# Software-pipelining the vector engine's S5 block loop: rotation tables, CP matrices, and the state pass split into helpers, with the next block prepared during the current one

A Trainium2 kernel in raw Bass, reviewed for correctness before it was run.

## The reference

~~~python
import math
import jax
import jax.numpy as jnp
from jax import lax
import numpy as np
D_MODEL = 1024
BATCH = 1
SEQ = 512
DEPTH = 2
N_HEADS = 8
Q_LORA = 256
KV_LORA = 128
QK_NOPE = 64
QK_ROPE = 32
QK_DIM = QK_NOPE + QK_ROPE
V_DIM = 64
ATTN_WIDTH = N_HEADS * V_DIM
ROPE_THETA = 10000.0
Q_BLOCK = 128
D_SSM = 512
GROUP_CH = 16
N_GROUPS = D_SSM // GROUP_CH
STATE = 64
DT_MIN = 0.001
DT_MAX = 0.1
D_FF = ((8 * D_MODEL + 3 * 256 - 1) // (3 * 256)) * 256
IN_COLS = Q_LORA + KV_LORA + QK_ROPE + D_SSM + 2 * D_MODEL
EPS = 1e-6
kernel_name = "mla_s5_gated_hybrid_encoder"
def _rmsnorm(x, g):
    xf = x.astype(jnp.float32)
    y = xf * lax.rsqrt(jnp.mean(xf * xf, axis=-1, keepdims=True) + EPS)
    return (y * g.astype(jnp.float32)).astype(x.dtype)
def _rope(x, cos, sin):
    half = x.shape[-1] // 2
    x1, x2 = x[..., :half], x[..., half:]
    c = cos[None, :, None, :].astype(x.dtype)
    s = sin[None, :, None, :].astype(x.dtype)
    return jnp.concatenate([x1 * c - x2 * s, x2 * c + x1 * s], axis=-1)
def _mla(cq, ckv, k_rope, cos, sin, q_lat_g, w_uq, kv_lat_g, w_uk, w_uv, q_norm_g, k_norm_g):
    bsz, seq, _ = cq.shape
    cq = _rmsnorm(cq, q_lat_g)
    ckv = _rmsnorm(ckv, kv_lat_g)
    q = (cq @ w_uq).reshape(bsz, seq, N_HEADS, QK_DIM)
    k_nope = (ckv @ w_uk).reshape(bsz, seq, N_HEADS, QK_NOPE)
    v = (ckv @ w_uv).reshape(bsz, seq, N_HEADS, V_DIM)
    k_r = jnp.broadcast_to(k_rope[:, :, None, :], (bsz, seq, N_HEADS, QK_ROPE))
    k = jnp.concatenate([k_nope, k_r], axis=-1)
    q = _rmsnorm(q, q_norm_g)
    k = _rmsnorm(k, k_norm_g)
    q = jnp.concatenate([q[..., :QK_NOPE], _rope(q[..., QK_NOPE:], cos, sin)], axis=-1)
    k = jnp.concatenate([k[..., :QK_NOPE], _rope(k[..., QK_NOPE:], cos, sin)], axis=-1)
    scale = 1.0 / math.sqrt(QK_DIM)
    n_blk = seq // Q_BLOCK
    qb = q.reshape(bsz, n_blk, Q_BLOCK, N_HEADS, QK_DIM).transpose(1, 0, 2, 3, 4)
    def attend(qi):
        s = jnp.einsum('bqhd,bkhd->bhqk', qi, k, preferred_element_type=jnp.float32) * scale
        p = jax.nn.softmax(s, axis=-1)
        return jnp.einsum('bhqk,bkhv->bqhv', p.astype(v.dtype), v)
    o = lax.map(attend, qb)
    return o.transpose(1, 0, 2, 3, 4).reshape(bsz, seq, ATTN_WIDTH)
def _scan_combine(left, right):
    a1, b1 = left
    a2, b2 = right
    return a1 * a2, a2 * b1 + b2
def _s5_bidir(u, lam_re, lam_im, log_dt, b_re, b_im, c_re, c_im, d_skip):
    bsz, seq, _ = u.shape
    uf = u.astype(jnp.float32)
    ug = uf.reshape(bsz, seq, N_GROUPS, GROUP_CH).astype(jnp.complex64)
    y = d_skip.astype(jnp.float32) * uf
    for direction in range(2):
        lam = lax.complex(lam_re[direction].astype(jnp.float32), lam_im[direction].astype(jnp.float32))
        dt = jnp.exp(log_dt[direction].astype(jnp.float32))[:, None]
        lam_bar = jnp.exp(lam * dt)
        bmat = lax.complex(b_re[direction].astype(jnp.float32), b_im[direction].astype(jnp.float32))
        b_bar = ((lam_bar - 1.0) / lam)[..., None] * bmat
        bu = jnp.einsum('bsgc,gpc->bsgp', ug, b_bar)
        a = jnp.broadcast_to(lam_bar[None, None], (1, seq, N_GROUPS, STATE))
        _, states = lax.associative_scan(_scan_combine, (a, bu), reverse=(direction == 1), axis=1)
        cmat = lax.complex(c_re[direction].astype(jnp.float32), c_im[direction].astype(jnp.float32))
        y = y + jnp.real(jnp.einsum('bsgp,gcp->bsgc', states, cmat)).reshape(bsz, seq, D_SSM)
    return y.astype(u.dtype)
def _swiglu(x, w_gate, w_up, w_down):
    return (jax.nn.silu(x @ w_gate) * (x @ w_up)) @ w_down
def setup_inputs(seed: int = 0) -> dict:
    key = jax.random.key(seed)
    ks = jax.random.split(key, 32)
    def nrm(k, shape, fan_in):
        return jax.random.normal(k, shape, jnp.float32) * (fan_in ** -0.5)
    def gain(k, shape):
        return 1.0 + 0.02 * jax.random.normal(k, shape, jnp.float32)
    L = DEPTH
    n_idx = jnp.arange(STATE, dtype=jnp.float32)
    lam_re = -0.5 + 0.01 * jax.random.normal(ks[15], (L, 2, N_GROUPS, STATE), jnp.float32)
    lam_im = math.pi * n_idx + 0.01 * jax.random.normal(ks[16], (L, 2, N_GROUPS, STATE), jnp.float32)
    log_dt = jax.random.uniform(ks[17], (L, 2, N_GROUPS), jnp.float32,
                                minval=math.log(DT_MIN), maxval=math.log(DT_MAX))
    return {
        "x": jax.random.normal(ks[0], (BATCH, SEQ, D_MODEL), jnp.float32),
        "norm1_g": gain(ks[1], (L, D_MODEL)),
        "w_in": nrm(ks[2], (L, D_MODEL, IN_COLS), D_MODEL),
        "q_lat_g": gain(ks[3], (L, Q_LORA)),
        "w_uq": nrm(ks[4], (L, Q_LORA, N_HEADS * QK_DIM), Q_LORA),
        "kv_lat_g": gain(ks[5], (L, KV_LORA)),
        "w_uk": nrm(ks[6], (L, KV_LORA, N_HEADS * QK_NOPE), KV_LORA),
        "w_uv": nrm(ks[7], (L, KV_LORA, N_HEADS * V_DIM), KV_LORA),
        "q_norm_g": gain(ks[8], (L, QK_DIM)),
        "k_norm_g": gain(ks[9], (L, QK_DIM)),
        "w_attn_up": nrm(ks[10], (L, ATTN_WIDTH, D_MODEL), ATTN_WIDTH),
        "ssm_lam_re": lam_re,
        "ssm_lam_im": lam_im,
        "ssm_log_dt": log_dt,
        "ssm_b_re": nrm(ks[11], (L, 2, N_GROUPS, STATE, GROUP_CH), 2 * GROUP_CH),
        "ssm_b_im": nrm(ks[12], (L, 2, N_GROUPS, STATE, GROUP_CH), 2 * GROUP_CH),
        "ssm_c_re": nrm(ks[13], (L, 2, N_GROUPS, GROUP_CH, STATE), 2 * STATE),
        "ssm_c_im": nrm(ks[14], (L, 2, N_GROUPS, GROUP_CH, STATE), 2 * STATE),
        "ssm_d": jax.random.normal(ks[18], (L, D_SSM), jnp.float32),
        "w_glu": nrm(ks[19], (L, D_SSM, 2 * D_MODEL), D_SSM),
        "w_o": nrm(ks[20], (L, D_MODEL, D_MODEL), D_MODEL),
        "norm2_g": gain(ks[21], (L, D_MODEL)),
        "w_ffn_gate": nrm(ks[22], (L, D_MODEL, D_FF), D_MODEL),
        "w_ffn_up": nrm(ks[23], (L, D_MODEL, D_FF), D_MODEL),
        "w_ffn_down": nrm(ks[24], (L, D_FF, D_MODEL), D_FF),
    }
def reference(x, norm1_g, w_in, q_lat_g, w_uq, kv_lat_g, w_uk, w_uv, q_norm_g, k_norm_g,
              w_attn_up, ssm_lam_re, ssm_lam_im, ssm_log_dt, ssm_b_re, ssm_b_im, ssm_c_re,
              ssm_c_im, ssm_d, w_glu, w_o, norm2_g, w_ffn_gate, w_ffn_up, w_ffn_down):
    seq = x.shape[1]
    inv_freq = 1.0 / (ROPE_THETA ** (jnp.arange(0, QK_ROPE, 2, dtype=jnp.float32) / QK_ROPE))
    ang = jnp.arange(seq, dtype=jnp.float32)[:, None] * inv_freq[None, :]
    cos, sin = jnp.cos(ang), jnp.sin(ang)
    o1 = Q_LORA
    o2 = o1 + KV_LORA
    o3 = o2 + QK_ROPE
    o4 = o3 + D_SSM
    o5 = o4 + D_MODEL
    for l in range(DEPTH):
        xn = _rmsnorm(x, norm1_g[l])
        proj = xn @ w_in[l]
        cq, ckv, k_rope = proj[..., :o1], proj[..., o1:o2], proj[..., o2:o3]
        u = proj[..., o3:o4]
        gate_a = jax.nn.sigmoid(proj[..., o4:o5])
        gate_b = jax.nn.sigmoid(proj[..., o5:])
        attn = _mla(cq, ckv, k_rope, cos, sin, q_lat_g[l], w_uq[l], kv_lat_g[l], w_uk[l],
                    w_uv[l], q_norm_g[l], k_norm_g[l])
        branch_a = attn @ w_attn_up[l]
        y = _s5_bidir(u, ssm_lam_re[l], ssm_lam_im[l], ssm_log_dt[l], ssm_b_re[l], ssm_b_im[l],
                      ssm_c_re[l], ssm_c_im[l], ssm_d[l])
        z = jax.nn.gelu(y) @ w_glu[l]
        branch_b = z[..., :D_MODEL] * jax.nn.sigmoid(z[..., D_MODEL:])
        x = x + (gate_a * branch_a + gate_b * branch_b) @ w_o[l]
        x = x + _swiglu(_rmsnorm(x, norm2_g[l]), w_ffn_gate[l], w_ffn_up[l], w_ffn_down[l])
    return x
_drawn_inputs = setup_inputs
def setup_inputs(seed=0):
    import zlib
    import numpy as np
    out = dict(_drawn_inputs(seed))
    spreads = {}
    factors = {'norm1_g': 7.756,
     'q_lat_g': 8.0,
     'kv_lat_g': 8.0,
     'q_norm_g': 8.0,
     'k_norm_g': 8.0,
     'ssm_lam_re': 8.0,
     'ssm_b_re': 3.269,
     'ssm_b_im': 3.287,
     'ssm_c_re': 3.261,
     'ssm_c_im': 3.247,
     'norm2_g': 2.679}
    for name, (base, spread) in spreads.items():
        noise = np.random.default_rng([zlib.crc32(name.encode()), seed]).standard_normal(out[name].shape)
        drawn = base * np.exp(spread * noise) if base else spread * noise
        out[name] = jnp.asarray(drawn.astype(out[name].dtype))
    for name, factor in factors.items():
        out[name] = (out[name] * factor).astype(out[name].dtype)
    return out
~~~

## The kernel before

This version passed the check below.

Parts that the change does not touch are left out, as marked.

~~~python
from contextlib import ExitStack
import numpy as np
import concourse.bass as bass
from concourse import mybir
ALU = mybir.AluOpType
ACT = mybir.ActivationFunctionType
AX = mybir.AxisListType
F32 = mybir.dt.float32
F32R = mybir.dt.float32r
P = 128
D_MODEL, SEQ, DEPTH = 1024, 512, 2
HEADS, QK, NOPE, ROPE, VD = 8, 96, 64, 32, 64
Q_LORA, KV_LORA = 256, 128
D_SSM, GCH, STATE = 512, 16, 64
D_FF = ((8 * D_MODEL + 3 * 256 - 1) // (3 * 256)) * 256
EPS = 1e-6
THETA = 10000.0
KT = D_MODEL // P
TT = SEQ // P
QC, LC = Q_LORA // P, (Q_LORA + KV_LORA) // P
LAT = Q_LORA + KV_LORA + ROPE
HALF = ROPE // 2
PAIRS = HEADS // 2
UNITS = 2 * TT
FB = D_FF // P
CHUNK = P // GCH
NCH = SEQ // CHUNK
BLOCKS = D_SSM // P
BG = P // GCH
PG = BG // 2
C8 = PG * 2
NPW = CHUNK + 1
KW = (2 * CHUNK - 1) * GCH
HC = D_MODEL // 2
S_U, S_LAT, S_GATE, S_ATT, S_UP, S_GLU, S_WO, S_FFN, S_DOWN = 0, 4, 8, 24, 28, 32, 40, 48, 92
SLABS = 116
RING = 4
STAGES = 2
AHEAD = 3
DOWN_SLABS = 12
C32 = BLOCKS * C8
PAR = 3 * C32 + 2 * C32 * GCH
DEEP = 3
QKV = 2 * (QK + NOPE + VD)
QKC = 2 * (QK + NOPE)
GCOLS = 2 * KT + LC
SM_SCALE = 1.0 / float(np.sqrt(QK))
MAGIC = 12582912.0
TWO_PI = 2 * np.pi
PI_A, PI_B = 6.28125, 0.00193500518798828125
PI_C = TWO_PI - PI_A - PI_B
PI_IN = 3.1415925
def build(nc, xT, stream, gcols, gqk, grows, dskip, params, cmat, rope, ident_in, out):
    with ExitStack() as ctx:
        def sem(name):
            return ctx.enter_context(nc.semaphore(name))
        def sb(name, shape, dt=F32):
            return ctx.enter_context(nc.sbuf_tensor(name, shape, dt))
        X = sb("X", [P, KT, SEQ])
# ... lines 60 to 71 left out
        SS = sb("SS", [P, SEQ])
        RS = sb("RS", [P, SEQ])
# ... lines 74 to 81 left out
        KD = sb("KD", [GCH, BG * GCH])
        KR = sb("KR", [P, TT, ROPE])
# ... lines 84 to 87 left out
        ARENA = 109 * 1024
        ctx.enter_context(nc.sbuf_tensor("arena", [P, ARENA // 4 + 8], F32))
# ... lines 90 to 99 left out
        XGB = KT * SEQ * 4 * 2
# ... lines 101 to 113 left out
        LZ = r.take("LZ", [P, TT, LAT])
        U = r.take("U", [P, BG, NCH])
        Call = r.take("Call", [P, BLOCKS, 2, C8 * GCH])
        rot = r.take("rot", [P, 3, C32])
        pwc = r.take("pwc", [P, 2, C32, NPW])
        pwi = r.take("pwi", [P, 2, C32, CHUNK])
        BB = r.take("BB", [P, 2, C32, GCH])
        BBb = r.take("BBb", [P, 2, C8, GCH])
        tmpp = r.take("tmpp", [P, 2, C8 // 2, P])
        BPI = r.take("BPI", [P, 2, C8, P])
        work_at = r.at
        work = r.take("work", [P, 2, C8 * NPW * GCH])
        in_at = r.at
        InT = r.take("InT", [P, 2, C8, P])
        CP = r.take("CP", [P, 2, C8, NPW * GCH])
        TR = r.take("TR", [P, 2, C8, NCH])
        decay = r.take("decay", [P, C8, NCH])
        S = r.take("S", [P, 2, C8, NCH])
        Toep = r.take("Toep", [P, BG, P])
        Kf = Region(work_at).take("Kf", [GCH, BG, KW])
        r2 = Region(in_at)
        RV = r2.take("RV", [P, 2, C8 * NCH])
        RT = r2.take("RT", [P, 2, C8 * NCH])
# ... lines 137 to 142 left out
        uT = Region(r.at - BG * P * 4).take("uT", [P, CHUNK, NCH])
        r2 = Region(r.at - BG * P * 4 - C8 * NCH * 8 - C8 * NCH * 12)
        lsq = r2.take("lsq", [P, TT, LAT])
        ssm_end = r.at
# ... lines 147 to 151 left out
        QW = r.take("QW", [P, TT, 2, QK])
        KW_ = r.take("KW_", [P, TT, 2, QK])
# ... lines 154 to 177 left out
        u_scr = nc.dram_tensor("u_scr", [BLOCKS, CHUNK, P, NCH], F32).ap()
        y_scr = nc.dram_tensor("y_scr", [BLOCKS, P, SEQ], F32).ap()
        ps = ctx.enter_context(nc.psum_tensor("ps", [P, 8, SEQ], F32))
# ... lines 181 to 219 left out
        k_ready = sem("k_ready")
        toep_loaded = sem("toep_loaded")
        v_ps = sem("v_ps")
        s_ready = sem("s_ready")
# ... lines 224 to 268 left out
        TURN = ((0, 0), (2, 1), (1, 6), (3, 7))
        block = ctx.enter_context(nc.Block())
        @block.sync
        def _(sp):
            for k in range(KT):
                sp.dma_start(X[:, k, :], xT[k]).then_inc(x_loaded, 16)
                if k < STAGES:
                    sp.dma_start(stage[:, k, :], stream[k]).then_inc(staged[k], 16)
            with sp.Fori(1, DEPTH * SLABS // STAGES) as i:
                for s in range(STAGES):
                    sp.wait_ge(wl_ready, STAGES * i + (s + 1 - STAGES))
# ... lines 280 to 285 left out
        def _(pool):
# ... lines 287 to 289 left out
            def remainder(n, s):
                pool.wait_ge(wh_ready, n + 1)
                pool.wait_ge(slab_done, n + 1)
                pool.tensor_tensor(wl[:, s, :], stage[:, s % STAGES, :], wh[:, s, :].bitcast(F32),
                                   ALU.subtract).then_inc(wl_ready, 1)
            with pool.Fori(0, DEPTH) as l:
                for n in range(S_GATE):
                    remainder(SLABS * l + n, n % RING)
                with pool.Fori(0, BLOCKS) as b:
                    for half in range(2):
                        if half == 0:
                            pool.wait_ge(pow_ready, l + 1)
                            pool.wait_ge(inT_ps, BLOCKS * l + b + 1)
                            pool.sem_inc(pool_entered, 1)
                        c0 = C8 // 2 * half
                        sh = [P, C8 // 2, CHUNK, GCH]
                        cols = bass.ds(C8 * b + c0, C8 // 2)
                        o = [BPI[:, r, c0:c0 + C8 // 2, :].rearrange("p c (s g) -> p c s g", g=GCH) for r in range(2)]
                        w = [pwi[:, r, cols, :][:, :, :, None].broadcast_to(sh) for r in range(2)]
                        a = [BB[:, r, cols, :][:, :, None, :].broadcast_to(sh) for r in range(2)]
                        t = [tmpp[:, r].rearrange("p c (s g) -> p c s g", g=GCH) for r in range(2)]
                        pool.tensor_tensor(o[0], a[0], w[0], ALU.mult)
# ... lines 312 to 347 left out
                v_rest(PAIRS * l)
                with pool.Fori(0, PAIRS - 1) as hp:
                    normed(PAIRS * l + hp + 1)
                    rotated()
                    v_rest(PAIRS * l + hp + 1)
                with pool.Fori(0, (SLABS - S_UP) // RING) as i:
                    for s in range(RING):
                        remainder(SLABS * l + S_UP + RING * i + s, s)
        @block.scalar
        def _(act):
# ... lines 358 to 366 left out
            act.sem_inc(y_sent, 16)
            act.sem_inc(toep_loaded, 128)
            with act.Fori(0, DEPTH) as l:
                act.wait_ge(slab_done, RING + SLABS * l)
                act.dma_start(gcol[:], gcols[l]).then_inc(gain_loaded, 16)
# ... lines 372 to 420 left out
                act.wait_ge(u_sent, 64 * l + 64)
                with act.Fori(0, BLOCKS) as b:
                    act.dma_start(U[:].rearrange("p g k -> p (g k)"),
                                  u_scr[b].rearrange("s (c g) k -> (s c) (g k)", g=BG)).then_inc(u_loaded, 16)
# ... lines 425 to 430 left out
                    for j in range(4):
                        split(l, S_GATE + AHEAD + 4 * b + j, (AHEAD + j) % RING)
                        if j == 1:
# ... lines 434 to 440 left out
                            for s in range(CHUNK):
                                at = (CHUNK - 1 - s) * GCH
                                act.dma_start(Toep[s * GCH:(s + 1) * GCH, :, :], Kf[:, :, at:at + P])\
                                   .then_inc(toep_loaded, 16)
                        if j == 3:
                            act.wait_ge(y_done, BLOCKS * l + b + 2)
# ... lines 447 to 516 left out
                turned(PAIRS * l)
                with act.Fori(0, PAIRS - 1) as hp:
                    units(hp, False)
                units(PAIRS - 1, True)
                act.wait_ge(o_ready, PAIRS * l + PAIRS + 1)
                act.wait_ge(y_sent, 16 * (BLOCKS * l + BLOCKS + 1))
                act.dma_start(yT[:].rearrange("p b s k -> p b (s k)"),
                              y_scr.rearrange("b p n -> p b n")).then_inc(y_loaded, 16)
                for j in range(4):
# ... lines 526 to 530 left out
                    act.activation(gel[:, j % 2, :].rearrange("p (k s) -> p s k", s=CHUNK), yT[:, j, :, :],
                                   ACT.Gelu_apprx_tanh).then_inc(gelu_ready, 1)
                with act.Fori(0, KT // 4) as i:
                    for j in range(4):
                        m = 4 * i + j
# ... lines 536 to 538 left out
                        act.activation(sig[:, j % 2, :], ps[:, 5 + 2 * (j % 2), :], ACT.Sigmoid).then_inc(sig_ready, 1)
                with act.Fori(0, KT // 4) as i:
                    for j in range(4):
                        m = 4 * i + j
                        split(l, S_WO + AHEAD + m, (AHEAD + j) % RING)
                        act.wait_ge(xm_ready, KT * l + m + 5)
                        act.wait_ge(x2_ready, KT * l + m + 1)
                        copy(xg2h[:, m, :], X[:, m, :], scale=gcol[:, bass.ds(m + KT, 1)])
                        act.activation(sq[:, j % 2, :], X[:, m, :], ACT.Square).then_inc(x2h_ready, 1)
                act.wait_ge(stat_ready, 2 * l + 2)
                act.activation(RS[:], ps[:, 0, :], ACT.Sqrt, bias=eps[:], scale=1.0 / D_MODEL).then_inc(rms_ready, 1)
                with act.Fori(0, FB // 2) as i:
                    for j in range(4):
                        split(l, S_FFN + AHEAD + 4 * i + j, (AHEAD + j) % RING)
                        if j % 2:
# ... lines 554 to 557 left out
                            copy(hidh[:, 2 * i + b, :], hid[:, b, :]).then_inc(hidh_ready, 1)
                with act.Fori(0, 5) as i:
                    for j in range(4):
                        split(l, S_DOWN + AHEAD + 4 * i + j, (AHEAD + j) % RING)
                split(l, SLABS - 1, RING - 1)
        @block.vector
        def _(dve):
            tt, ts, stt, cp = dve.tensor_tensor, dve.tensor_scalar, dve.scalar_tensor_tensor, dve.tensor_copy
            MUL, ADD, SUB = ALU.mult, ALU.add, ALU.subtract
# ... lines 567 to 578 left out
            with dve.Fori(0, DEPTH) as l:
# ... lines 580 to 597 left out
                dve.drain()
                ts(f(15, 2), f(15, 2), MAGIC, None, SUB)
                dve.drain()
                for c in (PI_A, PI_B, PI_C):
                    stt(f(13, 2), f(15, 2), -c, f(13, 2), MUL, ADD)
                    dve.drain()
                ts(f(3, 2), f(13, 2), PI_IN, -PI_IN, ALU.min, ALU.max)
                dve.drain()
                ts(f(5, 2), f(3, 2), -1.0, None, MUL)
                dve.drain()
                tt(f(5, 2), f(5, 2), f(3, 2), ALU.min)
                dve.drain()
                ts(f(5, 2), f(5, 2), TWO_PI / 4, None, ADD).then_inc(ang_ready, 1)
                dve.wait_ge(rms_ready, 2 * l + 1)
                dve.reciprocal(RS[:], RS[:]).then_inc(rs_ready, 1)
                dve.drain()
                for j in range(4):
                    dve.wait_ge(slab_done, RING + SLABS * l + S_U + j + 1)
                    if j:
                        dve.wait_ge(u_sent, 64 * l + 16 * j)
                    tt(uT[:].rearrange("p s k -> p k s"), ps[:, j, :].rearrange("p (k s) -> p k s", s=CHUNK),
                       RS[:].rearrange("p (k s) -> p k s", s=CHUNK), MUL).then_inc(u_taken, 1)
                    if j == 1:
                        dve.wait_ge(rcol_ps, l + 1)
                        cp(rscol[:], ps[:, 5, 0::P]).then_inc(rcol_ready, 1)
                        dve.wait_ge(trig_ready, l + 1)
                        tt(f(17), f(7), f(11), MUL)
                        tt(f(18), f(7), f(9), MUL)
                        tt(f(20), lre, lre, MUL)
                        tt(f(21), lim, lim, MUL)
                        dve.drain()
                        ts(f(19), f(17), 1.0, None, SUB)
                        tt(f(20), f(20), f(21), ADD)
                        dve.drain()
                        dve.reciprocal(f(20), f(20))
                        tt(f(22), f(19), lre, MUL)
                        tt(f(23), f(18), lim, MUL)
                        tt(f(24), f(18), lre, MUL)
                        tt(f(25), f(19), lim, MUL)
                        dve.drain()
                        tt(f(22), f(22), f(23), ADD)
                        tt(f(24), f(24), f(25), SUB)
                        dve.memset(pwr[:, 0, :, 0], 1.0)
                        dve.memset(pwr[:, 1, :, 0], 0.0)
                        cp(pwr[:, :, :, 1], f(17, 2))
                        dve.drain()
                        tt(f(22), f(22), f(20), MUL)
                        tt(f(24), f(24), f(20), MUL)
                        for m in (1, 2, 4):
                            w = [pwr[:, r, :, m:m + 1].broadcast_to([P, C32, m]) for r in range(2)]
                            a = [pwr[:, r, :, 1:m + 1] for r in range(2)]
                            o = [pwr[:, r, :, m + 1:2 * m + 1] for r in range(2)]
                            t = [work[:, r, 0:C32 * m].rearrange("p (c m) -> p c m", m=m) for r in range(2)]
                            complex_product(o, a, w, t)
                            dve.drain()
                        w = [f(22 + 2 * r)[:, :, None].broadcast_to([P, C32, GCH]) for r in range(2)]
                        t = [work[:, r, 0:C32 * GCH].rearrange("p (c g) -> p c g", g=GCH) for r in range(2)]
                        complex_product([BB[:, 0], BB[:, 1]], [Bv[:, 0], Bv[:, 1]], w, t)
                        for r in range(2):
                            cp(pwi[:, r, 0::2, :], pwr[:, r, 0::2, CHUNK - 1::-1])
                            cp(pwi[:, r, 1::2, :], pwr[:, r, 1::2, 0:CHUNK])
                            cp(pwc[:, r, 0::2, :], pwr[:, r, 0::2, :])
                            last = cp(pwc[:, r, 1::2, :], pwr[:, r, 1::2, ::-1])
                        dve.drain().then_inc(pow_ready, 1)
                dve.wait_ge(lat_rms, l + 1)
                dve.reciprocal(lst[:], lst[:])
                kr = LZ[:, :, LC * P:LAT]
                tt(kr, kr, grow[:, 1:2, :].broadcast_to([P, TT, ROPE]), MUL)
                dve.drain()
                for t in range(TT):
                    ts(LZ[:, t, 0:Q_LORA], LZ[:, t, 0:Q_LORA], lst[:, 0, t:t + 1], None, MUL)
                    ts(LZ[:, t, Q_LORA:LC * P], LZ[:, t, Q_LORA:LC * P], lst[:, 1, t:t + 1], None, MUL)
                k1_, k2_ = LZ[:, :, LC * P:LC * P + HALF], LZ[:, :, LC * P + HALF:LAT]
                cos, sin = csb[:, 0, :, :], csb[:, 1, :, :]
                for o, a, b in ((0, k1_, cos), (1, k2_, sin), (2, k2_, cos), (3, k1_, sin)):
                    tt(krt[:, o, :, :], a, b, MUL)
                dve.drain()
                tt(KR[:, :, 0:HALF], krt[:, 0, :, :], krt[:, 1, :, :], SUB)
                tt(KR[:, :, HALF:ROPE], krt[:, 2, :, :], krt[:, 3, :, :], ADD)
                for o, trig, g in ((0, cos, 0), (1, sin, 1), (2, cos, 1), (3, sin, 0)):
                    tt(ctab[:, o, :, :], trig, grow[:, 0:1, g * HALF:(g + 1) * HALF].broadcast_to([P, TT, HALF]), MUL)
                dve.drain().then_inc(latn_ready, 1)
                def gate(b, j):
                    dve.wait_ge(slab_done, RING + SLABS * l + S_GATE + 4 * b + (j + 1))
                    tt(gates[:, 4 * b + j, :], ps[:, j % 2, :], RS[:], MUL).then_inc(gate_free, 1)
                with dve.Fori(0, BLOCKS) as b:
                    cols = bass.ds(C8 * b, C8)
                    cp(TR[:, 0, :, 0], rot[:, 2, cols])
                    cp(TR[:, 1, :, 0], rot[:, 1, cols])
                    cp(decay[:], rot[:, 0, cols][:, :, None].broadcast_to([P, C8, NCH]))
                    dve.drain()
                    dve.memset(decay[:, :, 0], 0.0)
                    m = 1
                    while m < NCH:
                        w = [TR[:, r, :, m - 1:m].broadcast_to([P, C8, m]) for r in range(2)]
                        a = [TR[:, r, :, 0:m] for r in range(2)]
                        o = [TR[:, r, :, m:2 * m] for r in range(2)]
                        t = [work[:, r, 0:C8 * m].rearrange("p (c m) -> p c m", m=m) for r in range(2)]
                        if m == 1:
                            dve.wait_ge(toep_loaded, 128 * (BLOCKS * l + b + 1))
                        complex_product(o, a, w, t)
                        dve.drain()
                        m *= 2
                    sh = [P, C8, NPW, GCH]
                    o = [CP[:, r].rearrange("p c (s g) -> p c s g", g=GCH) for r in range(2)]
                    w = [pwc[:, r, cols, :][:, :, :, None].broadcast_to(sh) for r in range(2)]
                    a = [Call[:, bass.ds(b, 1), r, :].rearrange("p o (c g) -> p (o c) g", g=GCH)[:, :, None, :]
                         .broadcast_to(sh) for r in range(2)]
                    t = [work[:, r, :].rearrange("p (c s g) -> p c s g", s=NPW, g=GCH) for r in range(2)]
                    tt(t[0], a[1], w[1], MUL)
                    tt(t[1], a[1], w[0], MUL)
                    dve.wait_ge(y_done, BLOCKS * l + b + 1)
                    tt(o[0], a[0], w[0], MUL)
                    tt(o[1], a[0], w[1], MUL)
                    cp(BBb[:], BB[:, :, cols, :])
                    dve.drain()
                    c0, c1 = (CP[:, r].rearrange("p c q -> p (c q)") for r in range(2))
                    tt(c0, c0, work[:, 0, :], SUB)
                    stt(c1, c1, -1.0, work[:, 1, :], MUL, SUB).then_inc(cp_ready, 1)
                    gate(b, 0)
                    dve.drain()
                    dve.wait_ge(v_ps, BLOCKS * l + b + 1)
                    T0, T1 = (TR[:, r].rearrange("p c k -> p (c k)") for r in range(2))
                    tt(RV[:, 0, :], ps[:, 2, :], T0, MUL)
                    tt(RV[:, 1, :], ps[:, 3, :], T0, MUL)
                    tt(RT[:, 0, :], ps[:, 3, :], T1, MUL)
                    tt(RT[:, 1, :], ps[:, 2, :], T1, MUL)
                    dve.drain()
                    tt(RV[:, 0, :], RV[:, 0, :], RT[:, 0, :], ADD)
                    tt(RV[:, 1, :], RV[:, 1, :], RT[:, 1, :], SUB)
                    dve.drain()
                    dec = decay[:].rearrange("p c k -> p (c k)")
                    for r in range(2):
                        dve.tensor_tensor_scan(RT[:, r, :], dec, RV[:, r, :], 0.0, MUL, ADD)
                    dve.memset(S[:, :, 0::2, 0], 0.0)
                    dve.memset(S[:, :, 1::2, NCH - 1], 0.0)
                    dve.drain()
                    tt(RV[:, 0, :], RT[:, 0, :], T0, MUL)
                    tt(RV[:, 1, :], RT[:, 1, :], T0, MUL)
                    dve.drain()
                    tt(RT[:, 0, :], RT[:, 0, :], T1, MUL)
                    tt(RT[:, 1, :], RT[:, 1, :], T1, MUL)
                    dve.drain()
                    for r, op in ((0, SUB), (1, ADD)):
                        a, b_ = (w.rearrange("p (c k) -> p c k", k=NCH) for w in (RV[:, r, :], RT[:, 1 - r, :]))
                        tt(S[:, r, 0::2, 1:NCH], a[:, 0::2, 0:NCH - 1], b_[:, 0::2, 0:NCH - 1], op)
                        last = tt(S[:, r, 1::2, 0:NCH - 1], a[:, 1::2, NCH - 2::-1], b_[:, 1::2, NCH - 2::-1], op)
                    last.then_inc(s_ready, 1)
                    dve.wait_ge(k_copied, BLOCKS * l + b + 1)
                    mid = (CHUNK - 1) * GCH
                    kd = KD[:].rearrange("p (g c) -> p g c", c=GCH)
                    tt(kd, ident[0:GCH, None, 0:GCH].broadcast_to([GCH, BG, GCH]),
                       dsk[:, bass.ds(BG * (BLOCKS * l + b), BG)][:, :, None].broadcast_to([GCH, BG, GCH]), MUL)
                    for gi in range(2):
                        kv = ps[0:GCH, 4 + 2 * gi:6 + 2 * gi, :].rearrange("p b (h c) -> p (b h) c", h=2)
                        tt(Kf[:, gi::2, mid:P], Kf[:, gi::2, mid:P], kv[:, :, 0:GCH], ADD)
                    dve.drain()
                    tt(Kf[:, :, mid:P], Kf[:, :, mid:P], kd, ADD).then_inc(k_ready, 1)
                    gate(b, 1)
                    gate(b, 2)
                    gate(b, 3)
                    dve.drain()
                dve.wait_ge(latTh_ready, l + 1)
                for c in range(LC):
                    last = stt(latTl[:, c, :], ps[:, 5 + c, :], gcol[:, 2 * KT + c:2 * KT + c + 1],
                               latTh[:, c, :].bitcast(F32), MUL, SUB)
                last.then_inc(latT_ready, 1)
                def sums(n):
                    dve.wait_ge(qk_sq, n + 1)
                    dve.tensor_reduce(ast[:, 0, :], qks[:, :, 0:2 * QK].rearrange("p t (h q) -> p t h q", h=2),
                                      AX.X, ADD)
                    dve.tensor_reduce(ast[:, 1, :], qks[:, :, 2 * QK:QKC].rearrange("p t (h q) -> p t h q", h=2),
                                      AX.X, ADD)
                    dve.drain()
                    k2 = ast[:, 1, :].rearrange("p (t h) -> p t h", h=2)
                    tt(k2, k2, kss[:, :, None].broadcast_to([P, TT, 2]), ADD).then_inc(qk_ss, 1)
                def inverse(n):
                    dve.wait_ge(qk_rms, n + 1)
                    dve.reciprocal(ast[:], ast[:]).then_inc(qk_inv, 1)
                def turned(n):
                    for i, (c, bank) in enumerate(TURN):
                        dve.wait_ge(qkTh_ready, 4 * n + (i + 1))
                        stt(qkTl[:, c, :], ps[0:QK, bank, :], gcol2[:, c // 2:c // 2 + 1],
                            qkTh[:, c, :].bitcast(F32), MUL, SUB).then_inc(qkT_ready, 1)
                def output(hp):
                    dve.wait_ge(oh_ready, PAIRS * l + hp + 1)
                    tt(oTl[0:VD, hp, :], ps[0:VD, 4, :], oTh[0:VD, hp, :].bitcast(F32), SUB)
                    tt(oTl[VD:P, hp, :], ps[VD:P, 5, :], oTh[VD:P, hp, :].bitcast(F32), SUB).then_inc(o_ready, 1)
                def units(hp, first=False, last=False):
                    n = PAIRS * l + hp
                    for u in range(UNITS + 2):
                        at = UNITS * n + u
                        if u < UNITS:
                            e = u % DEEP
                            dve.wait_ge(score_ps, at + 1)
                            dve.reduce_max(mxs[:, e:e + 1], ps[:, u % 2, :], AX.X)
                            dve.drain()
                            ts(nmx[:, e:e + 1], mxs[:, e:e + 1], -SM_SCALE, None, MUL).then_inc(max_ready, 1)
                        if 1 <= u <= UNITS:
                            e = (u - 1) % DEEP
                            dve.wait_ge(exp_ready, at)
                            dve.reciprocal(prc[:, e:e + 1], psm[:, e:e + 1])
                            dve.drain()
                            ts(prob[:, e, :], prob[:, e, :], prc[:, e:e + 1], None, MUL).then_inc(prob_ready, 1)
                        if u == 1 and not first:
                            output(hp - 1)
                        if u >= 2:
                            v = u - 2
                            o = (slice(None), v // 2 % 2, slice(None), slice(v % 2 * P, (v % 2 + 1) * P))
                            dve.wait_ge(pTh_ready, at - 1)
                            tt(pTl[o], ps[:, 2 + v % 2, :].rearrange("p (t q) -> p t q", q=P),
                               pTh[o].bitcast(F32), SUB).then_inc(pT_ready, 1)
                        if not last:
                            if u == 1 + TT:
                                sums(n + 1)
                            if u == 2 + TT:
                                inverse(n + 1)
                    if not last:
                        turned(n + 1)
                sums(PAIRS * l)
                inverse(PAIRS * l)
                turned(PAIRS * l)
                units(0, first=True)
                with dve.Fori(1, PAIRS - 1) as hp:
                    units(hp)
                units(PAIRS - 1, last=True)
                output(PAIRS - 1)
                dve.wait_ge(gate_done, 2 * KT * l + 2 * KT)
                for j in range(4):
                    dve.wait_ge(slab_done, RING + SLABS * l + S_UP + j + 1)
                    for c in range(2):
                        m = 2 * j + c
                        tt(gates[:, m, :], gates[:, m, :], ps[:, 2 * (j % 2) + c, :], MUL).then_inc(up_free, 1)
                    dve.wait_ge(gelu_ready, BLOCKS * l + j + 1)
                    cp(gyh[:, j, :], gel[:, j % 2, :])
                    dve.drain()
                    tt(gyl[:, j, :], gel[:, j % 2, :], gyh[:, j, :].bitcast(F32), SUB).then_inc(gy_ready, 1)
                with dve.Fori(0, KT // 4) as i:
                    for j in range(4):
                        m = 4 * i + j
                        mx = mix[:, j % 2, :]
                        dve.drain()
                        dve.wait_ge(sig_ready, KT * l + m + 1)
                        tt(mx, ps[:, 4 + 2 * (j % 2), :], sig[:, j % 2, :], MUL)
                        dve.drain()
                        tt(mx, mx, gates[:, KT + m, :], MUL)
                        dve.drain()
                        tt(mx, mx, gates[:, m, :], ADD)
# ... lines 846 to 849 left out
                dve.memset(SS[:], 0.0)
                with dve.Fori(0, KT // 4) as i:
                    for j in range(4):
                        m = 4 * i + j
# ... lines 854 to 856 left out
                        dve.wait_ge(x2h_ready, KT * l + m + 1)
                        stt(xg2l[:, m, :], X[:, m, :], gcol[:, bass.ds(m + KT, 1)], xg2h[:, m, :].bitcast(F32), MUL, SUB)
                        tt(SS[:], SS[:], sq[:, j % 2, :], ADD).then_inc(x2_ready, 1)
                dve.wait_ge(rms_ready, 2 * l + 2)
                dve.reciprocal(RS[:], RS[:]).then_inc(rs_ready, 1)
                dve.drain()
                with dve.Fori(0, FB // 2) as i:
                    for b in range(2):
                        at = FB * l + 2 * i + (b + 1)
# ... lines 866 to 883 left out
        def _(pe):
            def products(o, wt, x, start, stop):
                pe.matmul(o, wt[0], x[0], start=start, stop=False)
                pe.matmul(o, wt[0], x[1], start=False, stop=False)
                return pe.matmul(o, wt[1], x[0], start=False, stop=stop)
            def weight(s, a, n):
                return wh[:, s, a:a + n], wl[:, s, a:a + n]
# ... lines 891 to 896 left out
            pe.wait_ge(const_set, 1)
            with pe.Fori(0, DEPTH) as l:
                def ready(n):
                    pe.wait_ge(wl_ready, SLABS * l + n + 1)
                for j in range(4):
# ... lines 902 to 908 left out
                    if j == 0:
                        pe.matmul(ps[:, 4, :], ones[:], SS[:], start=True, stop=True).then_inc(stat_ready, 1)
                    if j == 1:
                        pe.wait_ge(rs_ready, 2 * l + 1)
# ... lines 913 to 927 left out
                enter()
                with pe.Fori(0, BLOCKS) as b:
                    nb = BLOCKS * l + b + 1
                    def gate(j):
# ... lines 932 to 938 left out
                    for r in range(2):
                        for c in range(C8):
                            last = pe.transpose(ps[:, 4 + 2 * r + c // 4, (c % 4) * P:(c % 4 + 1) * P],
                                                BPI[:, r, c, :], ident[:])
# ... lines 943 to 947 left out
                    for q in range(PG):
                        for gi in range(2):
                            for d in range(2):
                                c = 2 * q + d
                                rhs = U[:, 2 * q + gi, ::-1] if d else U[:, 2 * q + gi, :]
                                for r in range(2):
                                    last = pe.matmul(ps[gi * STATE:(gi + 1) * STATE, 2 + r, c * NCH:(c + 1) * NCH],
                                                     InT[:, r, c, gi * STATE:(gi + 1) * STATE], rhs,
                                                     start=True, stop=True)
                    last.then_inc(v_ps, 1)
                    pe.wait_ge(cp_ready, nb)
# ... lines 959 to 970 left out
                    gate(2)
                    pe.wait_ge(toep_loaded, 128 * (nb + 1))
                    pe.wait_ge(s_ready, nb)
                    enter()
                    for gi in range(2):
                        h = slice(gi * STATE, (gi + 1) * STATE)
                        for q in range(PG):
                            o = ps[0:NCH, 2 + gi, q * P:(q + 1) * P]
                            pe.matmul(o, U[:, 2 * q + gi, :], Toep[:, 2 * q + gi, :], start=True, stop=False)
                            for d in range(2):
                                c = 2 * q + d
                                at = (1 - d) * GCH
                                for r in range(2):
                                    last = pe.matmul(o, S[h, r, c, :], CP[h, r, c, at:at + P], start=False,
                                                     stop=(d == 1 and r == 1))
                    last.then_inc(y_done, 1)
# ... lines 987 to 1002 left out
                def qkv_tile(hp, t):
# ... lines 1004 to 1014 left out
                    last = products(o[:, 2 * QK:QKV], (latTh[:, QC, tok], latTl[:, QC, tok]),
                                    [w[:, 4 * QK:4 * QK + 2 * P] for w in wp], True, True)
                    last.then_inc(qkv_ps, 1)
                def turn(n):
# ... lines 1019 to 1025 left out
                def units(hp, last_pair):
                    n = PAIRS * l + hp
                    for u in range(UNITS + 3):
                        at = UNITS * n + u
                        if u < UNITS:
# ... lines 1031 to 1035 left out
                            products(ps[:, u % 2, :], (qkTh[:, h, tok], qkTl[:, h, tok]),
                                     (qkTh[:, 2 + h, :], qkTl[:, 2 + h, :]), True, True).then_inc(score_ps, 1)
                        if not last_pair and 1 <= u <= TT:
                            if u == 1:
# ... lines 1040 to 1066 left out
                turn(PAIRS * l)
                with pe.Fori(0, PAIRS - 1) as hp:
                    units(hp, False)
                units(PAIRS - 1, True)
                pe.wait_ge(o_ready, PAIRS * l + PAIRS + 1)
                for j in range(4):
# ... lines 1073 to 1080 left out
                enter()
                with pe.Fori(0, KT // 4) as i:
                    for j in range(4):
                        ready(S_GLU + 4 * i + j)
# ... lines 1085 to 1091 left out
                enter()
                with pe.Fori(0, KT // 4) as i:
                    for j in range(4):
                        ready(S_WO + 4 * i + j)
# ... lines 1096 to 1100 left out
                pe.wait_ge(x2_ready, KT * l + KT + 2)
                pe.matmul(ps[:, 0, :], ones[:], SS[:], start=True, stop=True).then_inc(stat_ready, 1)
                with pe.Fori(0, FB // 2) as i:
                    for j in range(4):
                        ready(S_FFN + 4 * i + j)
# ... lines 1106 to 1125 left out
def lay_out(x, norm1_g, w_in, q_lat_g, w_uq, kv_lat_g, w_uk, w_uv, q_norm_g, k_norm_g,
            w_attn_up, ssm_lam_re, ssm_lam_im, ssm_log_dt, ssm_b_re, ssm_b_im, ssm_c_re,
            ssm_c_im, ssm_d, w_glu, w_o, norm2_g, w_ffn_gate, w_ffn_up, w_ffn_down):
    L = DEPTH
    def cols(w, n):
        _, k, m = w.shape
        return w.reshape(L, k // P, P, m // n, n).transpose(0, 3, 2, 1, 4)
# ... lines 1133 to 1136 left out
    w_u = w_in[:, :, LAT:LAT + D_SSM].reshape(L, D_MODEL, BLOCKS, BG, GCH).transpose(0, 1, 2, 4, 3)
    put(S_U, 4, cols(w_u.reshape(L, D_MODEL, D_SSM), P))
    put(S_LAT, 4, w_in[:, :, :LAT].reshape(L, 4, 2, P, LAT).transpose(0, 1, 3, 2, 4))
    put(S_GATE, 2 * KT, cols(w_in[:, :, LAT + D_SSM:], P))
    put(S_ATT, PAIRS, cols(w_uq, 2 * QK))
    put(S_ATT, PAIRS, cols(w_uk, P), 4 * QK)
    put(S_ATT, PAIRS, cols(w_uv, P), 4 * QK + P)
    put(S_UP, 4, cols(w_attn_up, 2 * P))
    glu = np.concatenate([cols(w_glu[:, :, :D_MODEL], P), cols(w_glu[:, :, D_MODEL:], P)], -1)
    put(S_GLU, KT, glu)
    put(S_WO, KT, cols(w_o, P))
    put(S_FFN, 2 * FB, np.stack([cols(w_ffn_gate, P), cols(w_ffn_up, P)], 2))
    down = w_ffn_down.reshape(L, FB, P, 2, HC).transpose(0, 3, 2, 1, 4)
    for h in range(2):
# ... lines 1151 to 1176 left out
def kernel(**inputs):
    import concourse.bacc as bacc
    from concourse.bass_utils import run_bass_kernel_spmd
    data = lay_out(**{k: np.asarray(v) for k, v in inputs.items()})
    nc = bacc.Bacc("TRN2", target_bir_lowering=False, num_devices=1)
    arrays, args = {}, []
    for name, a in data.items():
        a = np.ascontiguousarray(a)
        arrays[f"in_{name}"] = a
        args.append(nc.dram_tensor(f"in_{name}", a.shape, mybir.dt.from_np(a.dtype), kind="ExternalInput").ap())
    args.append(nc.dram_tensor("out_x", (KT, P, SEQ), F32, kind="ExternalOutput").ap())
# ... lines 1188 to 1191 left out
~~~

## The change

The vector engine's per-block S5 work is split into `turns` (rotation table `TR` and `decay`), `matrices` (`CP` and `BBb`) and `s5` (scan, states, K diagonal and gates). The preparation for block b+1 moves into the tail of block b, so that it overlaps the Toeplitz DMAs and the Y matmuls and PE finds `CP` ready sooner. Since `work` shares its bytes with `Kf`, which is still being read by those DMAs, the doubling products in `turns` take their temporaries from `RT`. The wait on `toep_loaded` then moves to `matrices`, the first user of `work`.

~~~diff
--- before.py
+++ after.py
@@ -679,9 +679,9 @@
                 dve.drain().then_inc(latn_ready, 1)
                 def gate(b, j):
                     dve.wait_ge(slab_done, RING + SLABS * l + S_GATE + 4 * b + (j + 1))
                     tt(gates[:, 4 * b + j, :], ps[:, j % 2, :], RS[:], MUL).then_inc(gate_free, 1)
-                with dve.Fori(0, BLOCKS) as b:
+                def turns(b):
                     cols = bass.ds(C8 * b, C8)
                     cp(TR[:, 0, :, 0], rot[:, 2, cols])
                     cp(TR[:, 1, :, 0], rot[:, 1, cols])
                     cp(decay[:], rot[:, 0, cols][:, :, None].broadcast_to([P, C8, NCH]))
@@ -691,14 +691,15 @@
                     while m < NCH:
                         w = [TR[:, r, :, m - 1:m].broadcast_to([P, C8, m]) for r in range(2)]
                         a = [TR[:, r, :, 0:m] for r in range(2)]
                         o = [TR[:, r, :, m:2 * m] for r in range(2)]
-                        t = [work[:, r, 0:C8 * m].rearrange("p (c m) -> p c m", m=m) for r in range(2)]
-                        if m == 1:
-                            dve.wait_ge(toep_loaded, 128 * (BLOCKS * l + b + 1))
+                        t = [RT[:, r, 0:C8 * m].rearrange("p (c m) -> p c m", m=m) for r in range(2)]
                         complex_product(o, a, w, t)
                         dve.drain()
                         m *= 2
+                def matrices(b):
+                    cols = bass.ds(C8 * b, C8)
+                    dve.wait_ge(toep_loaded, 128 * (BLOCKS * l + b + 1))
                     sh = [P, C8, NPW, GCH]
                     o = [CP[:, r].rearrange("p c (s g) -> p c s g", g=GCH) for r in range(2)]
                     w = [pwc[:, r, cols, :][:, :, :, None].broadcast_to(sh) for r in range(2)]
                     a = [Call[:, bass.ds(b, 1), r, :].rearrange("p o (c g) -> p (o c) g", g=GCH)[:, :, None, :]
@@ -713,8 +714,9 @@
                     dve.drain()
                     c0, c1 = (CP[:, r].rearrange("p c q -> p (c q)") for r in range(2))
                     tt(c0, c0, work[:, 0, :], SUB)
                     stt(c1, c1, -1.0, work[:, 1, :], MUL, SUB).then_inc(cp_ready, 1)
+                def s5(b, more):
                     gate(b, 0)
                     dve.drain()
                     dve.wait_ge(v_ps, BLOCKS * l + b + 1)
                     T0, T1 = (TR[:, r].rearrange("p c k -> p (c k)") for r in range(2))
@@ -752,12 +754,21 @@
                         kv = ps[0:GCH, 4 + 2 * gi:6 + 2 * gi, :].rearrange("p b (h c) -> p (b h) c", h=2)
                         tt(Kf[:, gi::2, mid:P], Kf[:, gi::2, mid:P], kv[:, :, 0:GCH], ADD)
                     dve.drain()
                     tt(Kf[:, :, mid:P], Kf[:, :, mid:P], kd, ADD).then_inc(k_ready, 1)
+                    if more:
+                        turns(b + 1)
                     gate(b, 1)
                     gate(b, 2)
+                    if more:
+                        matrices(b + 1)
                     gate(b, 3)
                     dve.drain()
+                turns(0)
+                matrices(0)
+                with dve.Fori(0, BLOCKS - 1) as b:
+                    s5(b, True)
+                s5(BLOCKS - 1, False)
                 dve.wait_ge(latTh_ready, l + 1)
                 for c in range(LC):
                     last = stt(latTl[:, c, :], ps[:, 5 + c, :], gcol[:, 2 * KT + c:2 * KT + c + 1],
                                latTh[:, c, :].bitcast(F32), MUL, SUB)
~~~

## The check

The check is the build for the chip, then a run in the instruction-level simulator with its race detector on. The run must end, and the outputs must be finite and agree with the reference within bounds. The ways it can end:

A. it passes
B. a data race: two accesses to the same memory (SBUF, PSUM or DRAM) that nothing orders, a PSUM bank conflict among them
C. a semaphore race: a wait that different increments can meet, or an increment or clear that is not ordered with a wait and can change what the wait sees
D. deadlock or hang: instructions wait on each other for ever, whether the build finds the cycle, the simulator stops, or the run times out
E. NaN or inf turns up in an output or on the way
F. wrong values: finite, but they differ from the reference by more than the check allows
G. a read of memory that was never written or still holds another tile's data, or an access out of bounds
H. the build refuses the kernel: no space, an operand or instruction that the hardware rules do not allow, or a check of the builder such as low-precision accumulation
I. the chip stops the program with an error

## The review, before the run

**RT as scratch (highest risk).** `r2 = Region(in_at)` places `RV` and then `RT` on the bytes of `InT`. `InT` is 2·8·128·4 = 8192 B per partition. `RV` and `RT` are 2·512·4 = 4096 B each, so `RT` is exactly `InT[:, 1]`. The old code first touched `RT` in a block after `dve.wait_ge(v_ps, ...)`, when PE had finished reading `InT`. `turns` now writes `RT` without that wait, so each call needs some other order.

*Calls `turns(b + 1)` inside the loop.*
- `InT` of block b is dead, because `v_ps` was awaited earlier in `s5`. The last reads of `RT`, by the `S` writes, are followed by a drain before `k_ready`.
- `InT` of block b+1 is filled from banks 4–7 after PE's next transposes. The fill must be on ScalarE: the vector loop has no such copy, and the Trainium skill's PSUM page says GpSimd and DMA cannot reach PSUM.
- PE's gate 3 reuses bank 1, so it should wait for the `gate_free` of `gate(b, 1)`, which now follows `turns(b + 1)`. Gate 3 comes after the visible `gate(2)` and, by slab order, before the next trip's transposes. These calls look ordered.

*Call `turns(0)` before the loop.*
- It runs right after `latn_ready`. Neither `v_ps` nor any `InT` semaphore is awaited.
- Pool builds `BPI` for block 0 once `pow_ready` reaches l+1. The vector engine raises that in the U phase at `j == 1`, well before `turns(0)`.
- PE transposes `BPI` after the latent slabs, ScalarE copies the result to `InT`, and PE reads `InT[:, r, c, ...]` for V.
- The vector engine's first increments after `turns(0)` are `cp_ready` and then `gate_free`. PE waits for `cp_ready` only after issuing the V matmuls. No `gate_free` of this layer is needed for gate 0 of block 0.
- A wait on `latn_ready` in an omitted line would not help, since that increment precedes `turns(0)`.
- So the temporaries at m = 1..32 (up to 256 of 512 columns in each half of `RT`) are unordered against ScalarE's write of `InT[:, 1]` and PE's read of it. If they land between the two, the imaginary part of V is also corrupted. This recurs in both layers.

**work and Kf.** `matrices(b + 1)` waits `toep_loaded` ≥ 128·(4l+b+2). With the initial 128, this means block b's eight DMAs out of `Kf` have landed. `turns` no longer uses `work`. Safe.

**CP and BBb.** `matrices(b + 1)` waits `y_done` ≥ 4l+b+2, which is block b's Y given the initial increment. PE's K and Y reads of block b are then finished. Safe.

**TR, decay, S.** `TR` and `decay` are read only by the vector engine, and drains separate the scan and products from the rewrite. `S` is still written after the next `v_ps`, behind the previous Y matmuls. Safe.

**Deadlock.** `gate(b, 2)` needs PE's gate 2, which comes before Y. `matrices(b + 1)` needs Y of b, whose inputs `s_ready`, `k_ready` and the Toeplitz DMAs were already released. Gate 3 needs `gate(b, 1)`, already issued. No cycle was found.

**Counts.** Per layer, `cp_ready` rises 1 + 3 = 4 times, `s_ready` and `k_ready` 4 each, and `gate_free` 16. These match the old loop.

**Indices and numerics.** The loop covers b = 0..2 and prepares 1..3; the peeled call is block 3. Slices with b+1 stay inside 32 columns. The arithmetic is unchanged, and no new unwritten read appears.

**Least trusted place:** `turns(0)` with `t = [RT[:, r, 0:C8 * m]...]`, before anything orders it against block 0's `InT`.

Chances: A 6%, B 84%, C 1%, D 3%, E 1%, F 3%, G 1%, H 1%, I 0%.

Forecast: B

## The result

The version failed with a data race.

~~~text
RaceCondition: Single-core race (core 0)
WRITE(RT_76) without proper synchronization with prior op READ(InT_68) which is PE instruction #239, but this WRITE is only synchronized with PE instructions through #197.
Prior Instruction I-3265 :  PE Matmult out=[dt.float32@ps_set+1536:[[4096, 64], [1, 64]]] in=[dt.float32@U_58_set:[[512, 128], [1, 64]], dt.float32@InT_68_set+1024:[[2048, 128], [1, 64]]] start_tensor_calc=True stop_tensor_calc=True tile_size=(128, 64) tile_position=(0, 0) 
Current Instruction I-1749 : DVE TensorTensor out=[dt.float32@RT_76_set:[[1024, 128], [1, 8]]] in=[dt.float32@TR_70_set+512:[[1024, 128], [64, 8]], dt.float32@TR_70_set+512:[[1024, 128], [64, 8]]] op=AluOpType.mult 
~~~

## The repair

A later version passed the same check. Against the failing version:

~~~diff
--- before.py
+++ after.py
@@ -674,31 +674,31 @@
                 dve.drain()
                 tt(KR[:, :, 0:HALF], krt[:, 0, :, :], krt[:, 1, :, :], SUB)
                 tt(KR[:, :, HALF:ROPE], krt[:, 2, :, :], krt[:, 3, :, :], ADD)
                 for o, trig, g in ((0, cos, 0), (1, sin, 1), (2, cos, 1), (3, sin, 0)):
                     tt(ctab[:, o, :, :], trig, grow[:, 0:1, g * HALF:(g + 1) * HALF].broadcast_to([P, TT, HALF]), MUL)
                 dve.drain().then_inc(latn_ready, 1)
                 def gate(b, j):
                     dve.wait_ge(slab_done, RING + SLABS * l + S_GATE + 4 * b + (j + 1))
                     tt(gates[:, 4 * b + j, :], ps[:, j % 2, :], RS[:], MUL).then_inc(gate_free, 1)
-                def turns(b):
+                def turns(b, tmp):
                     cols = bass.ds(C8 * b, C8)
                     cp(TR[:, 0, :, 0], rot[:, 2, cols])
                     cp(TR[:, 1, :, 0], rot[:, 1, cols])
                     cp(decay[:], rot[:, 0, cols][:, :, None].broadcast_to([P, C8, NCH]))
                     dve.drain()
                     dve.memset(decay[:, :, 0], 0.0)
                     m = 1
                     while m < NCH:
                         w = [TR[:, r, :, m - 1:m].broadcast_to([P, C8, m]) for r in range(2)]
                         a = [TR[:, r, :, 0:m] for r in range(2)]
                         o = [TR[:, r, :, m:2 * m] for r in range(2)]
-                        t = [RT[:, r, 0:C8 * m].rearrange("p (c m) -> p c m", m=m) for r in range(2)]
+                        t = [tmp[:, r, 0:C8 * m].rearrange("p (c m) -> p c m", m=m) for r in range(2)]
                         complex_product(o, a, w, t)
                         dve.drain()
                         m *= 2
                 def matrices(b):
                     cols = bass.ds(C8 * b, C8)
                     dve.wait_ge(toep_loaded, 128 * (BLOCKS * l + b + 1))
                     sh = [P, C8, NPW, GCH]
                     o = [CP[:, r].rearrange("p c (s g) -> p c s g", g=GCH) for r in range(2)]
                     w = [pwc[:, r, cols, :][:, :, :, None].broadcast_to(sh) for r in range(2)]
@@ -750,26 +750,26 @@
                     kd = KD[:].rearrange("p (g c) -> p g c", c=GCH)
                     tt(kd, ident[0:GCH, None, 0:GCH].broadcast_to([GCH, BG, GCH]),
                        dsk[:, bass.ds(BG * (BLOCKS * l + b), BG)][:, :, None].broadcast_to([GCH, BG, GCH]), MUL)
                     for gi in range(2):
                         kv = ps[0:GCH, 4 + 2 * gi:6 + 2 * gi, :].rearrange("p b (h c) -> p (b h) c", h=2)
                         tt(Kf[:, gi::2, mid:P], Kf[:, gi::2, mid:P], kv[:, :, 0:GCH], ADD)
                     dve.drain()
                     tt(Kf[:, :, mid:P], Kf[:, :, mid:P], kd, ADD).then_inc(k_ready, 1)
                     if more:
-                        turns(b + 1)
+                        turns(b + 1, RT)
                     gate(b, 1)
                     gate(b, 2)
                     if more:
                         matrices(b + 1)
                     gate(b, 3)
                     dve.drain()
-                turns(0)
+                turns(0, work)
                 matrices(0)
                 with dve.Fori(0, BLOCKS - 1) as b:
                     s5(b, True)
                 s5(BLOCKS - 1, False)
                 dve.wait_ge(latTh_ready, l + 1)
                 for c in range(LC):
                     last = stt(latTl[:, c, :], ps[:, 5 + c, :], gcol[:, 2 * KT + c:2 * KT + c + 1],
                                latTh[:, c, :].bitcast(F32), MUL, SUB)
                 last.then_inc(latT_ready, 1)
~~~

## Which parts matter

Each of these was run through the same check:

- the repair without its part at lines 695 to 695 (from `t = [RT[:, r, 0:C8 * m].rearrange("p (c m) -> p c m", m=m) for r in ra`) of the failing version: failed with a data race, as before

## Why

**The lines.** `r2 = Region(in_at)` lays `RV` and then `RT` over `InT`. `RV` is 2·8·64·4 = 4096 bytes per partition, so `RT` starts 1024 fp32 elements into `InT`. `InT[:, 0]` holds 8·128 = 1024 elements, so `RT` is exactly `InT[:, 1]`.

The version before the change used `work` for the doubling temporaries, and in the block loop touched `RT` only after `dve.wait_ge(v_ps, BLOCKS * l + b + 1)`. The change gives the doubling `t = [RT[:, r, 0:C8 * m].rearrange(...)...]` and calls `turns(0)` straight after `dve.drain().then_inc(latn_ready, 1)`. The first `v_ps` wait of the layer comes later, in `s5`.

**The message, decoded.**
- The DVE write goes to `RT_76_set:[[1024, 128], [1, 8]]`, which is `RT[:, 0, 0:8]`. Both inputs are `TR_70_set+512` with step 64 and count 8, which is `TR[:, 1, :, 0]`. This is a product of the doubling at m = 1, where C8·m = 8.
- The PE read is at `InT_68_set+1024`, 64 columns wide, which is `InT[:, 1, 0, 0:64]`. It writes `ps_set+1536`, bank 3. That fixes q = 0, gi = 0, d = 0, r = 1 in the V loop.
- `RT[:, 0, 0:8]` and `InT[:, 1, 0, 0:8]` are the same bytes. The write is ordered behind PE only through #197, and the read is #239.

**Why nothing orders them.** Pool builds `BPI` once `pow_ready` reaches l + 1, and the vector engine raises that at `j == 1` of the U phase. No printed wait then keeps PE from transposing block 0, having `InT` filled and, once `U` is loaded, starting the V matmuls before the vector engine has finished `turns(0)`. The waits that the vector engine passes before `turns(0)`, such as `slab_done`, `u_sent`, `rcol_ps` and `lat_rms`, do not report the end of the V matmuls. `v_ps` does: it is raised by the last of them.

**Which call.** The repair keeps `RT` in `turns(b + 1, RT)` and passes, so the calls inside `s5` are not at fault. They follow that block's `v_ps` wait. `turns(0)` is the faulty call. The message does not name the layer it belongs to, but PE instruction #239 can only be in layer 0: the printed transposes, V and Y matmuls of one layer's four blocks alone are 352.

**The repair.** Two lines do the work: `t = [tmp[:, r, 0:C8 * m]...]` and `turns(0, work)`. They take block 0's temporaries off `InT`. The run of parts confirms the first: without it `tmp` is ignored, `RT` is still used, and the race returns. The call without its `work` argument was not run alone. `def turns(b, tmp)` and `turns(b + 1, RT)` only carry the argument and keep the loop as it was.

This is a cure, because `turns(0)` no longer writes the bytes shared with `InT` and no checker is bypassed. `work` shares bytes with `Kf`, but it is safe at that point:
- `work` has 1152 columns per half, and the doubling needs at most 8·32 = 256.
- In layer 0 no earlier block has filled `Kf`. In layer 1 PE waited `toep_loaded` for the last block before its Y matmuls. The vector engine's power tables also use `work` earlier in the layer, as they did in the version that passed.
- The next fill of `Kf` needs PE's K products, and those need the `cp_ready` that `matrices(0)` raises after `turns(0)`.

Inside the loop `work` would be the wrong choice, since the Toeplitz DMAs may still be reading `Kf`. That is why the repair uses two different scratch buffers.

**Not settled.** No output of the failing version is shown, so whether its values came out wrong is unknown.

## On a chip

The fault can do harm on a chip: temporaries landing between the fill of `InT[:, 1]` and PE's read could spoil columns c = 0, 1, 4 and 5 of the imaginary part of V, and a fill landing over live temporaries would spoil `TR`. This rests on the buffer layout in the code and on the Trainium skill's "Trainium Architecture — The Big Picture", which says engines run in parallel, ordered only by semaphores, and that unsynchronised access to the same memory is a real hazard. How often the timing would hit is not shown.

## The review in hindsight

The review was right in letter and place. The deciding step was turning the region offsets into bytes, "`RT` is exactly `InT[:, 1]`", and then taking the two kinds of call apart: "It runs right after `latn_ready`. Neither `v_ps` nor any `InT` semaphore is awaited." It also closed off a possible hidden wait on `latn_ready` by noting that this increment precedes `turns(0)`. Its finding that the calls inside the loop "look ordered" agrees with the repair, which leaves `RT` there and passes.

One small gap is that it described the damage only on the V side. ScalarE's fill could also overwrite temporaries that the doubling still needs, and `TR` would then be wrong.

## What to carry to other kernels

When scratch is moved to another buffer, work out in bytes what else lives there, and find the wait that used to come before the buffer's first write. When a loop is software-pipelined, check the peeled first call on its own, against the uses before it and those after it: here the in-loop calls followed the `v_ps` wait of the block before them and came ahead of the `gate_free` that PE's gate 3 needs before the next `InT` fill, and the prologue call had no order against block 0's fill and read. One helper may need different scratch in the prologue and in the loop, as the passing repair does here.
